# A change to a kernel

A Trainium2 kernel in raw Bass. Each change is traced through the code before it is run; then its result is given, and at the end why.

## The inputs

From the reference program:

~~~python
D_MODEL = 1024
BATCH = 1
SEQ = 256
DEPTH = 2
N_A_LAYERS = DEPTH // 2
N_B_LAYERS = DEPTH - N_A_LAYERS
MIX_W = D_MODEL
MEM_LEN = 256
MEM_HEADS = 4
MEM_HEAD_DIM = 64
MEM_W = MEM_HEADS * MEM_HEAD_DIM
SEQ_MIX_W = MIX_W - MEM_W
HGRN_EXPAND = 128
HGRN_HEADS = SEQ_MIX_W // HGRN_EXPAND
HGRN_DK = HGRN_EXPAND
HGRN_DV = SEQ_MIX_W // HGRN_HEADS
HGRN_CHUNK = 64
SB_HEAD_DIM = 64
SB_HEADS = SEQ_MIX_W // SB_HEAD_DIM
SB_BLOCK = 128
A_IN_W = 4 * SEQ_MIX_W + MEM_W
B_IN_W = SEQ_MIX_W + MEM_W
N_GROUPS = 4
EXPERTS_PER_GROUP = 4
N_EXPERTS = N_GROUPS * EXPERTS_PER_GROUP
TOP_K_IN_GROUP = 2
D_EXPERT = 256
DEEPNORM_ALPHA = (2 * DEPTH) ** 0.25
DEEPNORM_BETA = (8 * DEPTH) ** -0.25
LN_EPS = 1e-5
RMS_EPS = 1e-6
DEPTH_2 = 1
N_MIXERS = 2
N_ATTN_LAYERS = (DEPTH_2 + N_MIXERS - 1) // N_MIXERS
N_SSM_LAYERS = DEPTH_2 // N_MIXERS
ATTN_HEAD_DIM = 64
ATTN_HEADS = D_MODEL // ATTN_HEAD_DIM
Q_BLOCK = 128
SSM_EXPAND = 2
SSM_D_INNER = SSM_EXPAND * D_MODEL
SSM_HEAD_DIM = 64
def setup_inputs(seed=0):
    out = dict(first_inputs(seed))
    for name, value in second_inputs(seed + 1).items():
        if name != "x":
            out[name + "_2"] = value
    return out
def setup_inputs(seed=0):
    import zlib
    import numpy as np
    out = dict(_drawn_inputs(seed))
    spreads = {}
    factors = {'mem': 3.185,
     'a_gnorm': 8.0,
     'w_mem_kv': 3.141,
     'b_group': 8.0,
     'b_router': 8.0,
     'ln_mix_b_2': 2.844,
     'ffn_conv_b_2': 8.0,
     'ln_ffn_b_2': 2.956,
     'ple_b_gate_2': 24.108}
    for name, (base, spread) in spreads.items():
        noise = np.random.default_rng([zlib.crc32(name.encode()), seed]).standard_normal(out[name].shape)
        drawn = base * np.exp(spread * noise) if base else spread * noise
        out[name] = __import__('jax').numpy.asarray(drawn.astype(out[name].dtype))
    for name, factor in factors.items():
        out[name] = (out[name] * factor).astype(out[name].dtype)
    return out
~~~

## The kernel

This version passes the check below. Parts that the changes do not touch are left out, as marked.

~~~python
import math
from contextlib import ExitStack
import concourse.bass as bass
from concourse import mybir
F32 = mybir.dt.float32
F32R = mybir.dt.float32r
I32 = mybir.dt.int32
I8 = mybir.dt.int8
ALU = mybir.AluOpType
ACT = mybir.ActivationFunctionType
AX = mybir.AxisListType.X
P = 128
D = 1024
T = 256
TB = T // P
KC = D // P
# ... lines 17 to 27 left out
ALPHA = 4 ** 0.25
ALPHA_2 = 2 ** 0.25
LN_EPS = 1e-5
# ... lines 31 to 36 left out
AHEAD = 3
LEVELS = (64, 32, 16, 8, 4, 2, 1)
# ... lines 39 to 43 left out
AT = {}
_at = 0
for _name, _k in _sizes:
    AT[_name] = _at
# ... lines 48 to 53 left out
PER_G = len(GROUP_ORDER)
# ... lines 55 to 61 stand in the diff
def _unit(name, h, n, banks, who):
    UNITS[name] = (h, n, banks, who)
    _order.append(name)
# ... lines 65 to 72 left out
_unit("MV0", AT["MV0"], 1, [2], "a")
# ... lines 74 to 80 stand in the diff
    _unit(_name, AT["B_KQ"] + _j, 1, [(3, 0, 1, 0, 1, 0, 1)[_j]], "v")
# ... lines 82 to 90 left out
def drained_by(name, who):
    upto = _order[:_order.index(name) + 1]
    return sum(who in UNITS[u][3] for u in upto)
def free_waits(name):
    i = _order.index(name)
    last = {}
# ... lines 97 to 102 left out
        self.eng, self.sem, self.n, self.dyn = eng, sem, 0, None
    def did(self, ins):
        ins.then_inc(self.sem, 1)
        self.n += 1
        return ins
    def settle(self, but=0):
        n = self.n - but
        self.eng.wait_ge(self.sem, n if self.dyn is None else self.dyn + n)
    def link(self, ins):
        self.did(ins)
        self.settle()
    def enter(self, i, per):
        self.dyn, self.at, self.per = i * per, self.n, per
# ... lines 116 to 118 left out
def build(nc, a, out, FAST_LIMIT=0):
    ctx = ExitStack()
    with ctx:
        def sb(name, shape, dt=F32):
            return ctx.enter_context(nc.sbuf_tensor(name, shape, dt))
        sems = {}
        def sem(name):
            if name not in sems:
                sems[name] = ctx.enter_context(nc.semaphore(name))
            return sems[name]
# ... lines 129 to 131 left out
        x_res = sb("x_res", [P, TB, D])
# ... lines 133 to 135 left out
        gain = sb("gain", [P, 2, D])
        mt_hi = sb("mt_hi", [P, KC, T], F32R)
        mt_lo = sb("mt_lo", [P, KC, T], F32R)
        perm = sb("perm", [P, TB, 2 * P], F32R)
# ... lines 140 to 142 left out
        mem_k = sb("mem_k", [P, 2, 2, T])
        mem_v = sb("mem_v", [P, 2, TB, MEM_W])
        ident = sb("ident", [P, P])
        ident_r = sb("ident_r", [P, P], F32R)
        zeros_r = sb("zeros_r", [P, P], F32R)
        ones = sb("ones", [P, P])
        neg_ones = sb("neg_ones", [P, P])
        before = sb("before", [P, P])
        upto = sb("upto", [P, P])
# ... lines 152 to 155 left out
        reset64 = sb("reset64", [P, 512])
# ... lines 157 to 165 stand in the diff
        f_bias = sb("f_bias", [P, 16])
        conv = sb("conv", [P, 4, FC])
        stats = sb("stats", [P, TB, 2, 6])
        mv = sb("mv", [P, TB, 2])
        var_eps = sb("var_eps", [P, 16])
        rstd = sb("rstd", [P, 16])
        peak = sb("peak", [P, 64])
        total = sb("total", [P, 16])
        rt = sb("rt", [P, 228])
        load_max = sb("load_max", [P, 1], I32)
        slot_gate = sb("slot_gate", [P, 2, 4])
        arena = sb("arena", [P, 9216])
        psum = ctx.enter_context(nc.psum_tensor("psum", [P, 8, 512], F32))
        def ar(at, *dims):
# ... lines 180 to 185 left out
            elif len(dims) == 3:
# ... lines 187 to 192 stand in the diff
        p_in_t = ar(8704, TB, 256)
        pp = [mem_k[:].rearrange("p l c t -> p (l c t)"), mem_v[:].rearrange("p l m c -> p (l m c)")]
        raw_in = [sem(f"raw_in{i}") for i in range(RING)]
        mem_in, small_in, gain_in = sem("mem_in"), sem("small_in"), sem("gain_in")
# ... lines 197 to 201 left out
        half_used = sem("half_used")
        drained_a, drained_v = sem("drained_a"), sem("drained_v")
        tr_done, tr_hi, tr_lo = sem("tr_done"), sem("tr_hi"), sem("tr_lo")
        small_h, small_l = sem("small_h"), sem("small_l")
        ln_done = sem("ln_done")
        var_ready, rstd_ready = sem("var_ready"), sem("rstd_ready")
# ... lines 208 to 211 left out
        def _(sp):
# ... lines 213 to 313 left out
            for half in range(2):
                for j in range(2):
# ... lines 316 to 322 stand in the diff
            for j in range(FC // 2):
# ... lines 324 to 441 left out
        def turned(b):
            return psum[:, 2 * b:2 * b + 2, :].rearrange("p c (k t) -> p c k t", t=P)
        r_log = rt[:, 0:40].rearrange("p (b e) -> p b e", b=2)
# ... lines 445 to 455 left out
        r_pos = rt[:, 192:204].rearrange("p (n g) -> p n g", g=4)
        r_i4 = rt[:, 208:216].rearrange("p (b e) -> p b e", b=2)
# ... lines 458 to 464 stand in the diff
            if dense:
# ... lines 466 to 470 left out
            return psum[:, 4 + 2 * b:6 + 2 * b, :].rearrange("p c (k t) -> p c k t", t=P)
# ... lines 472 to 479 stand in the diff
                return pe.matmul(o, l, r, start=start, stop=stop, skip_group_check=skip)
# ... lines 481 to 489 left out
            def fm_half(name, xh, xl, s=None, after=nothing):
                h, _, banks, _ = UNITS[name]
                free(name)
                if h:
                    pe.wait_ge(lo_split, h + 1)
                fm_products(h, banks[0], xh, xl, s, after)
# ... lines 496 to 561 left out
            def turn_block(s, n, b):
                pe.wait_ge(tr_lo, s)
                for k in range(KC):
                    if k % 4 == 0:
                        pe.wait_ge(ln_done, 4 * n + 2 * b + k // 4 + 1)
                    last = pe.transpose(turned(b)[:, k // 4, k % 4, :], x_res[:, b, P * k:P * k + P], ident[:])
                    if k % 4 == 3:
                        last.then_inc(tr_done, 1)
            def keep_busy(n, bank):
                for _ in range(n):
                    mm(psum[:, bank, :], zeros_r[:], zeros_r[:].rearrange("p (o n) -> p o n", o=1)
                       .to_broadcast([P, 4, P]), True, True)
# ... lines 574 to 585 left out
            turn(2, mixed, 0)
# ... lines 587 to 593 stand in the diff
                    pe.wait_ge(sem("x_ready"), decayed(st))
                else:
                    pe.wait_ge(drained_a, drained_by(f"A_Q{p}", "a"))
# ... lines 597 to 678 left out
            def project(s):
# ... lines 680 to 684 left out
                for b in range(TB):
                    free(f"O0{b}")
                    for half in range(2):
# ... lines 688 to 693 stand in the diff
                taken, chunks = (sem("b_taken"), B_CHUNK) if layer == 1 else (sem("fox_taken"), list(range(KC)))
                order = O_ROWS[layer][0] + O_ROWS[layer][1]
                for j in js:
                    for k in ks:
# ... lines 698 to 707 left out
                        if b and kk == 3:
                            last.then_inc(half_used, 1)
                return last
            def finish_projection(layer):
# ... lines 712 to 721 stand in the diff
                        split_ready(s + 2 * b + k // 4)
                    for i, x in enumerate((xt_hi, xt_lo)):
                        last = mm(psum[0:2 * n, bank, P * b:P * b + P], w[:, k, :, :].rearrange("p a e -> p (a e)"),
                                  x[:, k, P * b:P * b + P], k == 0 and i == 0, k == KC - 1 and i == 1)
# ... lines 726 to 773 stand in the diff
                    pe.wait_ge(s["perm_ready"], i + 1)
                    for q in range(2):
                        for b in range(TB):
# ... lines 777 to 782 stand in the diff
                        for k in range(2 * r, 2 * r + 2):
# ... lines 784 to 802 stand in the diff
# ... lines 803 to 821 left out
                def group(i, q, dense):
# ... lines 823 to 826 left out
                    def gate_up(j):
# ... lines 828 to 830 left out
                        for half in range(2):
# ... lines 832 to 834 left out
                            for b in range(nb):
                                for kk in range(4):
# ... lines 837 to 842 left out
                                    for n, (x, w) in enumerate(passes(xt_hi[:, k, ts], xt_lo[:, k, ts],
                                                                      wh[:, kk, :], wl[:, kk, :])):
# ... lines 845 to 850 stand in the diff
# ... lines 851 to 855 left out
                    def down(j):
# ... lines 857 to 875 left out
                        last.then_inc(half_used, 1)
# ... lines 877 to 884 stand in the diff
# ... lines 885 to 892 left out
# ... lines 893 to 898 stand in the diff
                    pe.wait_ge(s["xg_lo"], 4)
# ... lines 900 to 911 left out
                with pe.Else():
# ... lines 913 to 919 stand in the diff
# ... lines 920 to 1164 left out
        def _(act):
            own = Tally(act, sem("act_own"))
            done = [0]
            def fn(o, i, f, **kw):
                return act.activation(o, i, f, **kw)
            def round_to(upto):
                while done[0] < min(upto, HALVES):
                    h = done[0]
                    act.wait_ge(raw_in[h % RING], 32 * (h // RING + 1))
                    if h >= RING:
                        act.wait_ge(half_used, h - RING + 1)
                    fn(w_half(h, w_hi), w_half(h, raw), ACT.Copy).then_inc(hi_split, 1)
                    done[0] += 1
# ... lines 1178 to 1186 left out
            def split_block(s, b):
                for c in range(2):
                    act.wait_ge(tr_done, s + 2 * b + c + 1)
                    fn(of_block(xt_hi, b)[:, c, :, :], turned(b)[:, c, :, :], ACT.Copy).then_inc(tr_hi, 1)
            def copy_unit(name, dst, bank, scale=1.0, f=ACT.Copy):
                used(UNITS[name][0] + UNITS[name][1] - 1)
                fn(dst, psum[:, bank, 0:dst.free_size()], f, scale=scale).then_inc(drained_a, 1)
# ... lines 1194 to 1201 left out
            act.dma_start(small_w[:, 0:2, :], a["r_weights"]).then_inc(small_in, 16)
            act.dma_start(small_w[:, 2, 0:128], a["f_weights"]).then_inc(small_in, 16)
            act.dma_start(r_bias[:], a["r_bias"].rearrange("(o l) e -> o l e", o=1).to_broadcast([P, 2, 20]))\
# ... lines 1205 to 1210 stand in the diff
                return v[:, 2 * p:2 * p + 2, :].rearrange("p h t -> p (h t)")
            for j in range(3):
# ... lines 1213 to 1217 left out
                act.wait_ge(drained_v, j + 1)
                fn(k, k, ACT.Exp).then_inc(sem("k_ready"), 1)
# ... lines 1220 to 1226 stand in the diff
            for j in range(3):
# ... lines 1228 to 1283 left out
            round_to(AT["O0"] + 2)
# ... lines 1285 to 1305 stand in the diff
                    act.wait_ge(s["turned_perm"], i + 1)
                    fn(perm_t[:].rearrange("p q t -> p (q t)"), psum[:, 6, :], ACT.Copy).then_inc(s["perm_out"], 1)
                    for r in range(4):
# ... lines 1309 to 1318 stand in the diff
                    def rnd(upto):
# ... lines 1320 to 1356 left out
                    if not dense:
                        for c in range(2):
# ... lines 1359 to 1362 left out
                            fn(xt_hi[:, 4 * c:4 * c + 4, P * q:P * q + P], y_tile(c), ACT.Copy)\
# ... lines 1364 to 1369 stand in the diff
                        act.wait_ge(s["again_turned"], b + 1)
                        fn(of_block(xt_hi, b), again(b), ACT.Copy).then_inc(s["again_hi"], 1)
# ... lines 1372 to 1374 left out
                with act.Else():
# ... lines 1376 to 1389 stand in the diff
            round_to(AT["B_V"] + 4)
# ... lines 1391 to 1540 left out
        def _(dve):
# ... lines 1542 to 1557 left out
            def rest(o, whole, hi):
                return dve.tensor_tensor(o, whole, hi.bitcast(F32), ALU.subtract)
# ... lines 1560 to 1571 left out
            def split_block(s, b):
                for c in range(2):
                    dve.wait_ge(tr_hi, s + 2 * b + c + 1)
                    rest(of_block(xt_lo, b)[:, c, :, :], turned(b)[:, c, :, :], of_block(xt_hi, b)[:, c, :, :])\
                        .then_inc(tr_lo, 1)
            def copy_unit(name, dst, bank, scale=None, ahead=AHEAD):
                used(UNITS[name][0] + UNITS[name][1] - 1, ahead)
                src = psum[:, bank, 0:dst.free_size()]
                if scale is None:
                    ins = dve.tensor_copy(dst, src)
                else:
                    ins = dve.tensor_scalar(dst, src, scale, None, ALU.mult)
                ins.then_inc(drained_v, 1)
# ... lines 1585 to 1594 left out
            rest(w_lo[:, 0, HALF // 2:], raw[:, 0, HALF // 2:], w_hi[:, 0, HALF // 2:]).then_inc(lo_split, 1)
# ... lines 1596 to 1602 stand in the diff
            dve.tensor_scalar(c_pick[:], c_pick[:].bitcast(F32), -1.0, None, ALU.mult)\
                .then_inc(sem("pick_ready"), 1)
            for j in range(3):
# ... lines 1606 to 1609 left out
                dve.scalar_tensor_tensor(pair(hk, j), lf, math.log(HG_SCALE), psum[:, j, :], ALU.add, ALU.subtract)\
                    .then_inc(drained_v, 1)
                dve.tensor_tensor_scan(pair(hG, j), reset64[:], lf, 0.0, ALU.mult, ALU.add)\
                    .then_inc(sem("g_ready"), 1)
# ... lines 1614 to 1619 stand in the diff
                    last.then_inc(small_l, 1)
# ... lines 1621 to 1669 left out
            def a_merge(st):
# ... lines 1671 to 1682 left out
                else:
                    L = LEVELS[i]
# ... lines 1685 to 1690 left out
# ... lines 1691 to 1696 stand in the diff
# ... lines 1697 to 1766 left out
                def scale(b):
                    x, g = x_res[:, b, :], gain[:, 0, :]
                    src = x
                    if whole:
                        x, g = (v.rearrange("p (c n) -> p c n", c=2) for v in (x, g))
                        src = psum[:, 2 * b:2 * b + 2, :]
                    own.link(dve.scalar_tensor_tensor(x, src, mv[:, b, 0:1], g, ALU.subtract, ALU.mult))
                def shift(b):
                    dve.wait_ge(rstd_ready, first + b + 1)
                    for c in range(2):
                        cs = slice(512 * c, 512 * c + 512)
                        x = x_res[:, b, cs]
                        dve.scalar_tensor_tensor(x, x, rstd[:, b:b + 1], gain[:, 1, cs], ALU.mult, ALU.add)\
                            .then_inc(ln_done, 1)
# ... lines 1781 to 1805 left out
            def projected(layer):
                def ready(b):
                    h = AT[f"O{layer}"]
                    split_to(h + ((4, 6), (5, 5), (5, 5))[layer][b])
                    if b and layer == 2:
                        split_set(SETS["p"], n=2)
                    if b == 0:
                        dve.wait_ge(sem("o_done"), layer + 1)
                    else:
                        dve.wait_ge(half_used, h + 4)
                return ready
# ... lines 1817 to 1826 left out
            def place(layer, pair):
                for b in range(TB):
                    for q in range(2):
                        g = slice(q, q + 1) if pair is None else bass.ds(pair * 2 + q, 1)
# ... lines 1831 to 1858 stand in the diff
                own.link(dve.tensor_reduce(r_i4, r_t16.rearrange("p b g e -> p b e g"), AX, ALU.add))
                own.link(dve.tensor_reduce(r_m[:, 4, :], r_i4, AX, ALU.max))
                dve.tensor_tensor(r_e, r_i4, wide(r_m[:, 4, :]), ALU.subtract).then_inc(sem("expert_log"), 1)
                first_of(r_o1, r_i4, r_m[:, 4, :])
                dve.wait_ge(sem("group_exp"), layer + 1)
                own.link(dve.tensor_reduce(r_m[:, 2, :], r_g, AX, ALU.add))
                own.link(dve.reciprocal(r_m[:, 3, :], r_m[:, 2, :]))
                dve.wait_ge(sem("expert_exp"), layer + 1)
# ... lines 1867 to 1879 left out
                dve.nop().then_inc(sem("gated"), 1)
            def experts(layer):
# ... lines 1882 to 1888 stand in the diff
                        rest(xt_lo[:, 2 * r:2 * r + 2, :], slots_x(psum[:, 4 + r, :]),
                             xt_hi[:, 2 * r:2 * r + 2, :]).then_inc(s["xg_lo"], 1)
                def group(i, q, dense):
                    nb = TB if dense else 1
                    mark = [3 if q else START]
                    def spl(upto):
                        while mark[0] < upto:
                            h = base + mark[0]
                            dve.wait_ge(half_used, of_group(i, q, h - RING + 1, PER_G))
                            split_half(h, of_group(i, q, h + 1, PER_G))
                            mark[0] += 1
                    def used_g(n):
                        spl(n + 1 + AHEAD)
# ... lines 1902 to 1907 stand in the diff
# ... lines 1908 to 1915 left out
                    def h_rest(j):
                        dve.wait_ge(sem("ht_hi_ready"), of_group(i, q, e0 + j + 1, PER_GROUP))
# ... lines 1918 to 1923 stand in the diff
                    spl(8)
# ... lines 1925 to 1932 left out
                    if not dense:
                        for c in range(2):
                            dve.wait_ge(s["y_hi"], of_group(i, q, c + 1, 2))
                            rest(xt_lo[:, 4 * c:4 * c + 4, P * q:P * q + P], y_tile(c),
                                 xt_hi[:, 4 * c:4 * c + 4, P * q:P * q + P]).then_inc(s["y_lo"], 1)
# ... lines 1938 to 1943 stand in the diff
                        rest(of_block(xt_lo, b), again(b), of_block(xt_hi, b)).then_inc(s["again_lo"], 1)
# ... lines 1945 to 1953 left out
# ... lines 1954 to 1961 stand in the diff
# ... lines 1962 to 1998 left out
            for u in range(10):
                if u >= 2:
                    out_low(sem("b_hi"), sem("b_taken"), u - 2, B_CHUNK[u - 2])
                if u < 8:
                    maxima(u)
                    softplus(u)
                    if B_UNITS[u][0] == "M":
# ... lines 2006 to 2019 stand in the diff
            dve.scalar_tensor_tensor(f2, f1, -1.0, f1, ALU.mult, ALU.max).then_inc(sem("f_abs"), 1)
# ... lines 2021 to 2149 left out
_FULL = ["x", "mem", "a_w_in", "a_gnorm", "b_w_in", "w_kv_shared", "w_mem_kv", "w_o", "ln_mix_g", "ln_mix_b",
# ... lines 2151 to 2153 left out
def kernel(**inputs):
# ... lines 2155 to 2158 left out
    arrays = {n: np.ascontiguousarray(inputs[n]) for n in _FULL}
    def by_row(w):
        n = w.shape[-1]
        return np.ascontiguousarray(np.asarray(w).reshape(8, 128, n).transpose(1, 0, 2).reshape(128, 8 * n))
# ... lines 2163 to 2168 stand in the diff
    arrays["conv"] = np.ascontiguousarray(taps.reshape(4, 22, 128).transpose(2, 0, 1))
# ... lines 2170 to 2178 left out
~~~

## The check

Each version is built for the chip and then run in the instruction-level simulator with its race detector on. The run must end, and the outputs must be finite and agree with the reference within bounds. A version can fail by a data race, a semaphore race, a deadlock, NaN or inf, wrong values, a read of memory that it has not written, or a refusal by the build. The simulator fills memory that was never written with NaN and refuses most reads of bytes that still belong to an earlier tile. The race detector takes semaphore waits and drains, with what follows from them, as order. Queue order serves between TensorE's matmuls and transposes, except in the row-tile case below; on another engine it does not order a compute instruction's write after an earlier compute instruction's read, whatever the distance. It also counts as data races, when nothing orders them, two engines on one PSUM bank and 32-partition quadrant, reads included; two matmuls from different row tiles of one tiling mode into one bank and quadrant; and two Pool instructions in which different Q7 cores both read or both write the same 16 partitions, the cores being counted from each operand's start partition. A wait on an engine's compute instruction covers its earlier compute instructions. Most reads of SBUF or PSUM bytes last written under another tensor's name are refused, padding included.

## Change 1, to the kernel above

~~~diff
--- before.py
+++ after.py
@@ -55,7 +55,7 @@
 START = 2
 GATE_TILES = [(0, 0, 512), (0, 512, 512), (1, 0, 512), (1, 512, 256), (1, 768, 256)]
 GATE_BANK = [0, 1, 2, 3, 5]
-SETS = {"x": 0, "mem": 2, "O0": 4, "L0": 6, "L1": 10, "L2": 14, "L3": 18, "p": 22, "L4": 23, "L5": 27}
+SETS = {"x": 0, "mem": 2, "O0": 4, "L1": 6, "L3": 10, "p": 14, "L4": 15, "L5": 19}
 O_ROWS = {1: ((0, 1, 6, 7), (2, 3, 4, 5)), 2: ((0, 1, 2, 3), (4, 5, 6, 7))}
 UNITS = {}
 _order = []
@@ -74,7 +74,7 @@
 _unit("MV1", AT["MV1"], 1, [3], "a")
 _unit("O00", AT["O0"], 4, [0, 1], "v")
 _unit("O01", AT["O0"], 4, [2, 3], "v")
-_unit("MK1", AT["MK1"], 1, [4], "a")
+_unit("MK1", AT["MK1"], 1, [7], "a")
 _unit("B_V0", AT["B_V"], 2, [0, 2], "av")
 _unit("B_V1", AT["B_V"] + 2, 1, [1], "v")
 for _j, _name in enumerate(("B_K0", "B_Q0", "B_QM", "B_K1", "B_Q1", "B_K2", "B_Q2")):
@@ -157,9 +157,12 @@
         reset4 = sb("reset4", [P, 8])
         level_mask = sb("level_mask", [P, len(LEVELS) + 1, P], I8)
         neg_half = sb("neg_half", [P, 16])
-        r_w = sb("r_w", [P, 2, KC, 2, 20], F32R)
+        r_w = sb("r_w", [P, 2, KC, 20])
+        ln_fm = sb("ln_fm", [P, 2, 2, KC])
+        r_sums = sb("r_sums", [P, 2, 2, 20])
+        r_less = sb("r_less", [P, 2, 20])
+        r_more = sb("r_more", [P, 2, 20])
         f_w = sb("f_w", [P, KC, 2, 16], F32R)
-        r_both = sb("r_both", [P, 20])
         f_both = sb("f_both", [P, 16])
         c_pick = sb("c_pick", [P, 16], F32R)
         r_bias = sb("r_bias", [P, 2, 20])
@@ -187,6 +190,9 @@
                 v = v.rearrange("p (a b c) -> p a b c", a=dims[0], b=dims[1])
             return v
         small_w = ar(7680, 3, 160)
+        r_beta = ar(8192, 2, KC, 20)
+        x_hi, x_lo = (t[:].rearrange("p (b k) t -> p b (k t)", b=TB) for t in (mt_hi, mt_lo))
+        xt_raw = ar(0, KC, T)
         bias_sb, bias_fox = ar(1536, P), ar(1664, P)
         logits_t = ar(8192, T)
         pl_bias = ar(7680, D)
@@ -316,7 +322,7 @@
                     put(tm(a["attn_w_out_2"][0], 512 * j, half))
             put(rows(a["ple_w_proj_2"][0], 0))
             gains(a["ln_mix_g_2"][0], a["ln_mix_b_2"][0], 4)
-            sp.wait_ge(sem("logits"), 3)
+            sp.wait_ge(sem("logits"), 1)
             sp.dma_start(pl_bias, a["ple_b_gate_2"][0].rearrange("(o d) -> o d", o=1).to_broadcast([P, D]))\
                 .then_inc(sem("pl_bias_in"), 16)
             wu2 = a["ffn_w_up_2"][0]
@@ -458,7 +464,7 @@
         r_e2 = rt[:, 216:224].rearrange("p (b e) -> p b e", b=2)
         r_mx = rt[:, 224:225]
         MOE_SEMS = ("perm_ready", "turned_perm", "perm_out", "gathered", "xg_hi", "xg_lo", "y_sum", "y_hi",
-                    "y_lo", "slot_gates", "gates_out", "again_turned", "again_hi", "again_lo")
+                    "y_lo", "slot_gates", "again_turned", "again_hi", "again_lo")
         def of_group(i, q, n, per):
             return i * (2 * per) + (q * per + n)
         def h_bank(j, dense):
@@ -472,8 +478,7 @@
         def slots_x(v):
             return v.rearrange("p (k t) -> p k t", t=2 * P)
         def small_parts(part):
-            both = [(r_w[:, l, :, part, :], small_w[:, l, :].rearrange("p (k e) -> p k e", k=KC)) for l in range(2)]
-            return both + [(f_w[:, :, part, :], small_w[:, 2, 0:128].rearrange("p (k e) -> p k e", k=KC))]
+            return [(f_w[:, :, part, :], small_w[:, 2, 0:128].rearrange("p (k e) -> p k e", k=KC))]
         @block.tensor
         def _(pe):
             def mm(o, l, r, start, stop, skip=False):
@@ -587,7 +592,12 @@
             turn(3, mixed, 4)
             for j in range(3):
                 fm_half(f"A_Q{j}", xt_hi, xt_lo)
-            pe.wait_ge(tr_lo, 4)
+                if j == 1:
+                    pe.wait_ge(tr_lo, 4)
+                    pe.wait_ge(sem("r_sums_in"), 1)
+                    mm(psum[:, 5, 0:80], ones[:], r_sums[:].rearrange("p n l e -> p (n l e)"), True, True)\
+                        .then_inc(sem("r_summed"), 1)
+            pe.wait_ge(sem("r_sums_out"), 1)
             def a_step(st):
                 p, i = divmod(st, STEPS)
                 if i <= len(LEVELS):
@@ -688,6 +698,8 @@
                         split_ready(s + half)
                         for j in range(2):
                             last = tm_block(base + 2 * half + j, half, b, 2 * b + j, xt_hi, xt_lo)
+                        if b and half == 0:
+                            turn_raw(0, 0)
                     if b == 0:
                         last.then_inc(sem("o_done"), 1)
             def project_chunks(layer, ks, b, js=(0, 1)):
@@ -712,10 +724,24 @@
                 project_chunks(layer, O_ROWS[layer][1][3:], 0).then_inc(sem("o_done"), 1)
                 for j in range(2):
                     project_chunks(layer, O_ROWS[layer][1], 1, (j,))
+                    if layer == 1 and j == 0:
+                        turn_raw(1, 0)
                     if layer == 2 and j == 0:
                         pe.wait_ge(p_in, 16)
                         turn(SETS["p"], p_in_t, 0, n=2)
-            n_logits = [0]
+            def turn_raw(layer, b):
+                for c in range(2):
+                    pe.wait_ge(sem("sum_ready"), 4 * layer + 2 * b + c + 1)
+                    for k in range(4 * c, 4 * c + 4):
+                        last = pe.transpose(turned(b)[:, c, k % 4, :], x_res[:, b, P * k:P * k + P], ident[:])
+                    last.then_inc(sem("raw_turned"), 1)
+            def raw_logits(layer, b):
+                for k in range(KC):
+                    if k % 4 == 0:
+                        pe.wait_ge(sem("raw_out"), 4 * layer + 2 * b + k // 4 + 1)
+                    last = mm(psum[:, 4 + b, 0:20], xt_raw[:, k, P * b:P * b + P], r_w[:, layer, k, :],
+                              k == 0, k == KC - 1)
+                last.then_inc(sem("raw_logits"), 1)
             def logits_of(w, n, s, b, bank):
                 for k in range(KC):
                     if k % 4 == 0:
@@ -726,48 +752,38 @@
                 if b:
                     last.then_inc(sem("logits_t"), 1)
             def logits_back(n, both, bank):
-                n_logits[0] += 1
-                pe.wait_ge(sem("logits_copied"), n_logits[0])
+                pe.wait_ge(sem("logits_copied"), 1)
                 for b in range(TB):
                     last = mm(psum[:, bank, n * b:n * b + n], logits_t[0:2 * n, P * b:P * b + P], both[0:2 * n, :],
                               True, True)
                 last.then_inc(sem("logits"), 1)
             def start_sums(c):
                 for b in range(TB):
-                    for i, x in enumerate((mt_hi, mt_lo)):
-                        at = D * b + 512 * c
-                        mm(psum[:, 2 * b + c, :], ident_r[:], x[:].rearrange("p k t -> p (k t)")[:, at:at + 512],
-                           i == 0, False, skip=True)
+                    for i, x in enumerate((x_hi, x_lo)):
+                        mm(psum[:, 2 * b + c, :], ident_r[:], x[:, b, 512 * c:512 * c + 512], i == 0, False, skip=True)
             def experts(layer):
                 s = {n: sem(f"{n}{layer}") for n in MOE_SEMS}
                 base = AT[f"E{layer}"]
                 zeros_row = zeros_r[:].rearrange("p (o n) -> p o n", o=1).to_broadcast([P, 4, P])
-                t = SETS[f"L{2 * layer}"]
-                w = r_w[:, layer, :, :, :]
-                turn_block(t, 2 * layer, 0)
+                raw_logits(layer, 0)
                 if layer == 0:
-                    fm_half("MK1", mt_hi, mt_lo)
+                    def turn_within(share):
+                        if share == 0.5:
+                            turn_raw(0, 1)
+                    fm_half("MK1", mt_hi, mt_lo, None, turn_within)
                 else:
-                    keep_busy(14, 4)
-                logits_of(w, 20, t, 0, 6)
-                turn_block(t, 2 * layer, 1)
-                keep_busy(6, 5)
-                logits_of(w, 20, t, 1, 6)
-                keep_busy(3, 5)
-                logits_back(20, r_both, 6)
-                keep_busy(4, 5)
+                    turn_raw(1, 1)
+                    keep_busy(3, 0)
+                raw_logits(layer, 1)
+                keep_busy(8, 0)
                 pe.wait_ge(sem("group_ready"), layer + 1)
                 og = rt[:, 64:72]
-                mm(psum[:, 5, 0:4], before[:], og[:, 0:4], True, True)
-                mm(psum[:, 5, 4:8], ones[:], og[:, 0:4], True, False)
-                mm(psum[:, 5, 4:8], before[:], og[:, 4:8], False, True)
-                mm(psum[:, 5, 8:12], ones[:], og[:, 0:4], True, False)
-                mm(psum[:, 5, 8:12], ones[:], og[:, 4:8], False, True).then_inc(sem("counted"), 1)
-                if layer == 0:
-                    pe.wait_ge(drained_a, drained_by("MK1", "a"))
-                pe.wait_ge(sem("x_rest"), layer + 1)
-                start_sums(0)
-                start_sums(1)
+                mm(psum[:, 6, 0:4], before[:], og[:, 0:4], True, True)
+                mm(psum[:, 6, 4:8], ones[:], og[:, 0:4], True, False)
+                mm(psum[:, 6, 4:8], before[:], og[:, 4:8], False, True)
+                mm(psum[:, 6, 8:12], ones[:], og[:, 0:4], True, False)
+                mm(psum[:, 6, 8:12], ones[:], og[:, 4:8], False, True).then_inc(sem("counted"), 1)
+                keep_busy(8, 0)
                 pe.wait_ge(sem("placed"), layer + 1)
                 load = pe.value_load(load_max[0:1, 0:1], min_val=0, max_val=T)
                 def gather(i):
@@ -777,6 +793,7 @@
                             last = pe.transpose(psum[:, 6, T * q + P * b:T * q + P * b + P],
                                                 perm[:, b, P * q:P * q + P].bitcast(F32), ident[:])
                     last.then_inc(s["turned_perm"], 1)
+                    pe.wait_ge(sem("x_rest"), 2 * layer + 2)
                     for r in range(4):
                         if r == 2:
                             pe.wait_ge(s["perm_out"], i + 1)
@@ -784,19 +801,17 @@
                             o = psum[:, 4 + k // 2, T * (k % 2):T * (k % 2) + T]
                             n = 0
                             for b in range(TB):
-                                for x in (mt_hi, mt_lo):
-                                    xv = x[:].rearrange("p k t -> p (k t)")
-                                    last = mm(o, xv[:, D * b + P * k:D * b + P * k + P], perm[:, b, :],
-                                              n == 0, n == 3)
+                                for x in (x_hi, x_lo):
+                                    last = mm(o, x[:, b, P * k:P * k + P], perm[:, b, :], n == 0, n == 3)
                                     n += 1
                         last.then_inc(s["gathered"], 1)
                 def gates_of(i):
                     pe.wait_ge(sem("gated"), layer + 1)
-                    pe.wait_ge(s["xg_hi"], i * 4 + 2)
-                    pe.wait_ge(s["xg_lo"], i * 4 + 2)
+                    pe.wait_ge(s["xg_hi"], i * 4 + 4)
+                    pe.wait_ge(s["xg_lo"], i * 4 + 4)
                     for q in range(2):
                         for b in range(TB):
-                            last = mm(psum[:, 5, 4 * q:4 * q + 4], perm[:, b, P * q:P * q + P].bitcast(F32),
+                            last = mm(psum[:, 7, 4 * q:4 * q + 4], perm[:, b, P * q:P * q + P].bitcast(F32),
                                       r_gate[:, b, bass.ds(i * 2 + q, 1), :].rearrange("p a e -> p (a e)"),
                                       b == 0, b == 1)
                     last.then_inc(s["slot_gates"], 1)
@@ -845,6 +860,8 @@
                                         last = mm(psum[:, gu_bank(j, b), :], x, w, k == 0 and n == 0,
                                                   k == KC - 1 and n == 2)
                             last.then_inc(half_used, 1)
+                            if j == 1 and half == 0 and q == 0 and not dense:
+                                gates_of(i)
                     def turn_h(j):
                         pe.wait_ge(sem("h_ready"), of_group(i, q, e0 + j + 1, PER_GROUP))
                         for f in range(2):
@@ -877,8 +894,6 @@
                     gate_up(0)
                     if q and not dense:
                         scatter(i, 0)
-                    if q == 0 and not dense:
-                        pe.wait_ge(s["gates_out"], i + 1)
                     gate_up(1)
                     turn_h(0)
                     gate_up(2)
@@ -893,6 +908,8 @@
                     if q and not dense:
                         scatter(i, 1)
                 gather(0)
+                start_sums(0)
+                start_sums(1)
                 with pe.If(load > FAST_LIMIT):
                     pe.wait_ge(s["perm_out"], 1)
                     pe.wait_ge(s["xg_hi"], 4)
@@ -913,7 +930,6 @@
                     for i in range(PAIRS):
                         if i:
                             gather(i)
-                        gates_of(i)
                         for q in range(2):
                             group(i, q, False)
             pe.wait_ge(small_l, 1)
@@ -1205,6 +1221,7 @@
                 .then_inc(small_in, 16)
             act.dma_start(f_bias[:], a["attn_b_f_2"].to_broadcast([P, 16])).then_inc(small_in, 16)
             act.dma_start(conv[:], a["conv"]).then_inc(small_in, 16)
+            act.dma_start(ln_fm[:], a["ln_fm"]).then_inc(small_in, 16)
             act.dma_start(gain[:, 0, 0:SEQ_W], a["a_gnorm"].to_broadcast([P, SEQ_W])).then_inc(gnorm_in, 16)
             round_to(3)
             def pair(v, p):
@@ -1220,7 +1237,7 @@
                 if j == 0:
                     split_set(2)
                     split_set(3)
-                    act.wait_ge(small_in, 80)
+                    act.wait_ge(small_in, 96)
                     for v, w in small_parts(0):
                         last = fn(v, w, ACT.Copy)
                     last.then_inc(small_h, 1)
@@ -1285,21 +1302,26 @@
             def experts(layer):
                 base, e0 = AT[f"E{layer}"], 16 * layer
                 s = {n: sem(f"{n}{layer}") for n in MOE_SEMS}
-                def round_x():
-                    fn(mt_hi[:].rearrange("p k t -> p (k t)"), x_res[:].rearrange("p b d -> p (b d)"), ACT.Copy)\
-                        .then_inc(sem("x_rounded"), 1)
-                split_block(SETS[f"L{2 * layer}"], 0)
+                def raw_out(b):
+                    for c in range(2):
+                        act.wait_ge(sem("raw_turned"), 4 * layer + 2 * b + c + 1)
+                        fn(xt_raw[:, 4 * c:4 * c + 4, P * b:P * b + P], turned(b)[:, c, :, :], ACT.Copy)\
+                            .then_inc(sem("raw_out"), 1)
+                def round_x(b):
+                    act.wait_ge(ln_done, 8 * layer + 2 * b + 2)
+                    act.wait_ge(half_used, base)
+                    fn(x_hi[:, b, :], x_res[:, b, :], ACT.Copy).then_inc(sem("x_rounded"), 1)
+                raw_out(0)
+                round_to(base + 2)
                 if layer == 0:
-                    copy_unit("MK1", mem_k[:, 1, :, :].rearrange("p c t -> p (c t)"), 4)
-                split_block(SETS[f"L{2 * layer}"], 1)
-                round_x()
-                act.wait_ge(sem("logits_t"), layer + 1)
-                fn(logits_t[0:40, :], psum[0:40, 6, 0:T], ACT.Copy).then_inc(sem("logits_copied"), 1)
+                    raw_out(1)
+                    copy_unit("MK1", mem_k[:, 1, :, :].rearrange("p c t -> p (c t)"), 7)
+                    round_x(0)
+                else:
+                    round_x(0)
+                    raw_out(1)
                 round_to(base + 3)
-                act.wait_ge(sem("group_log"), layer + 1)
-                fn(rt[:, 40:48], rt[:, 40:48], ACT.Exp).then_inc(sem("group_exp"), 1)
-                act.wait_ge(sem("expert_log"), layer + 1)
-                fn(rt[:, 104:112], rt[:, 104:112], ACT.Exp).then_inc(sem("expert_exp"), 1)
+                round_x(1)
                 act.wait_ge(sem("placed"), layer + 1)
                 load = act.value_load(load_max[0:1, 0:1], min_val=0, max_val=T)
                 def gather(i):
@@ -1309,10 +1331,6 @@
                         act.wait_ge(s["gathered"], i * 4 + (r + 1))
                         fn(xt_hi[:, 2 * r:2 * r + 2, :], slots_x(psum[:, 4 + r, :]), ACT.Copy)\
                             .then_inc(s["xg_hi"], 1)
-                def gates_of(i):
-                    act.wait_ge(s["slot_gates"], i + 1)
-                    fn(slot_gate[:].rearrange("p q e -> p (q e)"), psum[:, 5, 0:8], ACT.Copy)\
-                        .then_inc(s["gates_out"], 1)
                 def group(i, q, dense):
                     nb = TB if dense else 1
                     mark = [3]
@@ -1364,6 +1382,10 @@
                                 .then_inc(s["y_hi"], 1)
                     rnd(PER_G + 3)
                 gather(0)
+                act.wait_ge(sem("group_log"), layer + 1)
+                fn(rt[:, 40:48], rt[:, 40:48], ACT.Exp).then_inc(sem("group_exp"), 1)
+                act.wait_ge(sem("expert_log"), layer + 1)
+                fn(rt[:, 104:112], rt[:, 104:112], ACT.Exp).then_inc(sem("expert_exp"), 1)
                 act.preload_act_table_set("silu_and_others")
                 with act.If(load > FAST_LIMIT):
                     for b in range(TB):
@@ -1376,14 +1398,13 @@
                     for i in range(PAIRS):
                         if i:
                             gather(i)
-                        gates_of(i)
                         for q in range(2):
                             group(i, q, False)
                 done[0] += GROUPS * PER_G
             split_set(4)
             split_set(5)
             copy_unit("MV1", mem_v[:, 1, :, :].rearrange("p m c -> p (m c)"), 3)
-            round_to(AT["O0"] + 7)
+            round_to(AT["O0"] + 5)
             experts(0)
             act.preload_act_table_set("natural_log_exp_and_others")
             split_block(SETS["L1"], 0)
@@ -1596,7 +1617,6 @@
             done[0] = 1
             split_set(1)
             split_to(3)
-            dve.tensor_tensor(r_both[0:40, :], ident[0:40, 0:20], ident[0:40, 20:40], ALU.add)
             dve.tensor_tensor(f_both[0:32, :], ident[0:32, 0:16], ident[0:32, 16:32], ALU.add)\
                 .then_inc(sem("both_ready"), 1)
             own.link(dve.tensor_tensor(c_pick[:], ident[:, 0:16], ident[:, 32:48], ALU.add))
@@ -1614,6 +1634,16 @@
                 if j == 0:
                     split_set(2)
                     split_set(3)
+                    dve.wait_ge(small_in, 96)
+                    whole_w = small_w[:, 0:2, :].rearrange("p l (k e) -> p l k e", k=KC)
+                    for o, part in ((r_w[:], 0), (r_beta, 1)):
+                        scale = ln_fm[:, :, part, :].rearrange("p l (k o) -> p l k o", o=1).to_broadcast([P, 2, KC, 20])
+                        own.did(dve.tensor_tensor(o, whole_w, scale, ALU.mult))
+                    own.settle()
+                    for n, v in enumerate((r_w[:], r_beta)):
+                        own.did(dve.tensor_reduce(r_sums[:, n, :, :], v.rearrange("p l k e -> p l e k"), AX, ALU.add))
+                    own.settle()
+                    dve.nop().then_inc(sem("r_sums_in"), 1)
                     dve.wait_ge(small_h, 1)
                     for (lo, whole), (hi, _) in zip(small_parts(1), small_parts(0)):
                         last = rest(lo, whole, hi)
@@ -1691,6 +1721,11 @@
             dve.wait_ge(consts, 2)
             a_logs(0)
             split_to(AT["A_Q"] + 3 + AHEAD)
+            dve.wait_ge(sem("r_summed"), 1)
+            summed_w = psum[:, 5, 0:80].rearrange("p (n l e) -> p n l e", n=2, l=2)
+            own.did(dve.tensor_scalar(r_less[:], summed_w[:, 0, :, :], -1.0, None, ALU.mult))
+            own.link(dve.tensor_tensor(r_more[:], summed_w[:, 1, :, :], r_bias[:], ALU.add))
+            dve.nop().then_inc(sem("r_sums_out"), 1)
             for n, h in enumerate(A_HALVES):
                 for st in range(3 * n, min(3 * n + 3, N_STEPS)):
                     if st + 1 < N_STEPS:
@@ -1831,28 +1866,75 @@
                         last = dve.tensor_scalar(perm[:, b, P * q:P * q + P], slot_no[:], r_pos[:, b, g],
                                                  r_og[:, b, g], ALU.is_equal, ALU.mult)
                 last.then_inc(sem(f"perm_ready{layer}"), 1)
-            def route(layer):
-                def x_rest():
-                    dve.wait_ge(sem("x_rounded"), layer + 1)
-                    rest(mt_lo[:].rearrange("p k t -> p (k t)"), x_res[:].rearrange("p b d -> p (b d)"),
-                         mt_hi[:].rearrange("p k t -> p (k t)")).then_inc(sem("x_rest"), 1)
-                x_rest()
-                dve.wait_ge(sem("logits"), layer + 1)
-                dve.wait_ge(small_in, 80)
-                own.link(dve.tensor_tensor(r_log, psum[:, 6, 0:40].rearrange("p (b e) -> p b e", b=2),
-                                           r_bias[:, layer, :].rearrange("p (o e) -> p o e", o=1)
-                                           .to_broadcast([P, 2, 20]), ALU.add))
+            def mix_norm(layer):
+                n, ready = 2 * layer, projected(layer)
+                sum_ready = sem("sum_ready")
+                def sums(b):
+                    for c in range(2):
+                        cs = slice(512 * c, 512 * c + 512)
+                        dve.scalar_tensor_tensor(x_res[:, b, cs], x_res[:, b, cs], ALPHA, psum[:, 2 * b + c, :],
+                                                 ALU.mult, ALU.add).then_inc(sum_ready, 1)
+                    for c in range(2):
+                        dve.wait_ge(sum_ready, 4 * layer + 2 * b + c + 1)
+                        own.did(dve.bn_stats(stats[:, b, c, :], x_res[:, b, 512 * c:512 * c + 512]))
+                    dve.nop().then_inc(drained_v, 1)
+                    own.settle()
+                    own.link(dve.bn_aggr(mv[:, b, :], stats[:, b, :, :].rearrange("p c s -> p (c s)")))
+                    dve.tensor_scalar(var_eps[:, b:b + 1], mv[:, b, 1:2], LN_EPS, None, ALU.add).then_inc(var_ready, 1)
+                def scale(b):
+                    dve.wait_ge(gain_in, 32 * (n + 1))
+                    dve.wait_ge(sem("raw_turned"), 4 * layer + 2 * b + 2)
+                    own.did(dve.scalar_tensor_tensor(x_res[:, b, :], x_res[:, b, :], mv[:, b, 0:1], gain[:, 0, :],
+                                                     ALU.subtract, ALU.mult))
+                def shift(b):
+                    dve.wait_ge(rstd_ready, 3 + 2 * n + b + 1)
+                    for c in range(2):
+                        cs = slice(512 * c, 512 * c + 512)
+                        dve.scalar_tensor_tensor(x_res[:, b, cs], x_res[:, b, cs], rstd[:, b:b + 1], gain[:, 1, cs],
+                                                 ALU.mult, ALU.add).then_inc(ln_done, 1)
+                def unscaled(b):
+                    dve.wait_ge(sem("raw_logits"), 2 * layer + b + 1)
+                    own.did(dve.scalar_tensor_tensor(r_log[:, b, :], r_less[:, layer, :], mv[:, b, 0:1],
+                                                     psum[:, 4 + b, 0:20], ALU.mult, ALU.add))
+                def scaled(b):
+                    dve.wait_ge(rstd_ready, 3 + 2 * n + b + 1)
+                    own.did(dve.scalar_tensor_tensor(r_log[:, b, :], r_log[:, b, :], rstd[:, b:b + 1],
+                                                     r_more[:, layer, :], ALU.mult, ALU.add))
+                ready(0)
+                sums(0)
+                scale(0)
+                own.settle()
+                shift(0)
+                ready(1)
+                sums(1)
+                scale(1)
+                unscaled(0)
+                unscaled(1)
+                own.settle(1)
+                scaled(0)
+                own.settle(1)
+                scaled(1)
+                own.settle()
+                choose_group(layer)
+                shift(1)
+                place_slots(layer)
+                for b in range(TB):
+                    dve.wait_ge(sem("x_rounded"), 2 * layer + b + 1)
+                    rest(x_lo[:, b, :], x_res[:, b, :], x_hi[:, b, :]).then_inc(sem("x_rest"), 1)
+            def choose_group(layer):
                 own.link(dve.tensor_reduce(r_m[:, 0, :], r_log[:, :, 0:4], AX, ALU.max))
                 dve.tensor_tensor(r_g, r_log[:, :, 0:4], wide(r_m[:, 0, :]), ALU.subtract)\
                     .then_inc(sem("group_log"), 1)
                 first_of(r_og, r_log[:, :, 0:4], r_m[:, 0, :])
                 dve.nop().then_inc(sem("group_ready"), 1)
+            def place_slots(layer):
                 dve.wait_ge(sem("counted"), layer + 1)
-                own.link(dve.tensor_copy(r_pos.rearrange("p n g -> p (n g)"), psum[:, 5, 0:12]))
+                own.link(dve.tensor_copy(r_pos.rearrange("p n g -> p (n g)"), psum[:, 6, 0:12]))
+                place(layer, None)
                 own.link(dve.tensor_reduce(r_mx, r_pos[:, 2, :], AX, ALU.max))
                 own.link(dve.tensor_copy(load_max[:], r_mx))
                 dve.nop().then_inc(sem("placed"), 1)
-                place(layer, None)
+            def weigh_experts(layer):
                 own.link(dve.tensor_tensor(
                     r_t16, r_log[:, :, 4:20].rearrange("p b (g e) -> p b g e", g=4),
                     r_og.rearrange("p b (g o) -> p b g o", o=1).to_broadcast([P, 2, 4, 4]), ALU.mult))
@@ -1882,7 +1964,6 @@
                 base, e0 = AT[f"E{layer}"], 16 * layer
                 s = {n: sem(f"{n}{layer}") for n in MOE_SEMS}
                 split_to(base + START)
-                load = dve.value_load(load_max[0:1, 0:1], min_val=0, max_val=T)
                 def gather(i):
                     for r in range(4):
                         dve.wait_ge(s["xg_hi"], i * 4 + (r + 1))
@@ -1902,6 +1983,9 @@
                         dve.wait_ge(half_used, of_group(i, q, base + n + 1, PER_G))
                     def gu_bank(j, b):
                         return 4 + 2 * (j % 2) + b if dense else 4 + j % 2
+                    def slot_gates():
+                        dve.wait_ge(s["slot_gates"], i + 1)
+                        own.link(dve.tensor_copy(slot_gate[:].rearrange("p q e -> p (q e)"), psum[:, 7, 0:8]))
                     def hidden(j):
                         used_g(G_AT[j] + 1)
                         dve.wait_ge(sem("silu_ready"), of_group(i, q, e0 + j + 1, PER_GROUP))
@@ -1918,6 +2002,9 @@
                         rest(ht_lo[:, j % 2, :, 0:P * nb],
                              psum[:, h_bank(j, dense), 0:2 * P * nb].rearrange("p (f t) -> p f t", f=2),
                              ht_hi[:, j % 2, :, 0:P * nb]).then_inc(sem("ht_lo_ready"), 1)
+                    if q == 0 and not dense:
+                        spl(6)
+                        slot_gates()
                     hidden(0)
                     hidden(1)
                     h_rest(0)
@@ -1938,6 +2025,8 @@
                     spl(PER_G + (START if q else 3))
                     assert mark[0] == PER_G + (START if q else 3)
                 gather(0)
+                weigh_experts(layer)
+                load = dve.value_load(load_max[0:1, 0:1], min_val=0, max_val=T)
                 with dve.If(load > FAST_LIMIT):
                     for b in range(TB):
                         dve.wait_ge(s["again_hi"], b + 1)
@@ -1954,8 +2043,7 @@
                 done[0] += GROUPS * PER_G
             split_set(4)
             split_set(5)
-            norm(0, ALPHA, projected(0), then=SETS["L0"], upto=AT["E0"] + 2)
-            route(0)
+            mix_norm(0)
             experts(0)
             norm(1, ALPHA, summed(0), whole=True, then=SETS["L1"], upto=AT["B_V"] + 4)
             copy_unit("B_V0", mixed[:, 1, 0:512], 2)
@@ -2006,14 +2094,13 @@
                         for hh in range(2):
                             mem_norm(2 * B_UNITS[u][1] + hh)
                 b_drain(u)
-            norm(2, ALPHA, projected(1), then=SETS["L2"], upto=AT["E1"] + 2)
-            route(1)
+            mix_norm(1)
             experts(1)
             norm(3, ALPHA, summed(1), whole=True, then=SETS["L3"], upto=AT["C_V"] + 4)
             f1, f2 = ar(4400, 32), ar(4432, 32)
-            dve.wait_ge(sem("logits_t"), 3)
+            dve.wait_ge(sem("logits_t"), 1)
             dve.tensor_copy(logits_t[0:32, :], psum[0:32, 4, 0:T]).then_inc(sem("logits_copied"), 1)
-            dve.wait_ge(sem("logits"), 3)
+            dve.wait_ge(sem("logits"), 1)
             own.link(dve.tensor_tensor(f1.rearrange("p (b h) -> p b h", b=2),
                                        psum[:, 4, 0:32].rearrange("p (b h) -> p b h", b=2),
                                        f_bias[:].rearrange("p (o h) -> p o h", o=1).to_broadcast([P, 2, 16]), ALU.add))
@@ -2163,6 +2250,8 @@
     router = [np.concatenate([np.asarray(inputs["w_group"][l]), np.asarray(inputs["w_router"][l])], axis=1)
               for l in range(2)]
     arrays["r_weights"] = np.ascontiguousarray(np.stack([by_row(r) for r in router], axis=1))
+    mix = np.stack([np.asarray(inputs["ln_mix_g"]), np.asarray(inputs["ln_mix_b"])], axis=1)
+    arrays["ln_fm"] = np.ascontiguousarray(mix.reshape(2, 2, 8, 128).transpose(3, 0, 1, 2))
     arrays["r_bias"] = np.concatenate([np.asarray(inputs["b_group"]), np.asarray(inputs["b_router"])], axis=1)
     arrays["f_weights"] = by_row(np.asarray(inputs["attn_w_in_2"])[0][:, 3 * 1024:])
     taps = np.concatenate([np.asarray(inputs["ffn_conv_w_2"])[0], np.asarray(inputs["ffn_conv_b_2"])], axis=0)
~~~

### Trace

1. Hunks in order.
- `SETS` loses L0 and L2. MK1 moves from bank 4 to bank 7.
- `r_w` becomes F32 [P,2,KC,20]. New: `ln_fm`, `r_sums`, `r_less`, `r_more`. `r_both` goes.
- New arena views: `r_beta` (8192), `xt_raw` (0..2047). `x_hi`/`x_lo` are views of `mt_hi`/`mt_lo`.
- SP waits `logits` 1 instead of 3. `gates_out` goes. `small_parts` keeps only `f_w`.
- PE: ones-matmul into bank 5; `turn_raw`, `raw_logits` (banks 4, 5); counts into bank 6; `start_sums` after `gather(0)`; gates into bank 7 inside `gate_up(1)`.
- ACT: `ln_fm` DMA, `small_in` 96, `raw_out`, per-block `round_x`, Exp after gather, no gate copy.
- DVE: folded weights, sums, `mix_norm`, `choose_group`, `place_slots`, `weigh_experts`, `slot_gates`. Host: `ln_fm`.

2. Set counts. x takes 0-1, mem 2-3, O0 4-5, L1 6-9, L3 10-13, p 14, L4 15-18, L5 19. The old p also took one count (22 to 23). The removed turns gave four counts each, so 10 becomes 6 and 18 becomes 10. The numbering agrees.

3. Weights. Host `mix.reshape(2, 2, 8, 128).transpose(3, 0, 1, 2)` gives element 128k+p at [p,l,part,k], as `by_row` does. Both multiplies are followed by `own.settle()`, the reductions by another, then `r_sums_in`. All `ones[:]` rows sum the partitions. The logit is ((−Σgw)·mean + Σxgw)·rstd + (Σβw + bias), the normalised product. `small_in` has six DMAs, so 96; both printed waits say 96. Waits in left-out lines are not visible. `r_beta` ends at 8512, beyond `small_w` (8160) and below `p_in_t` (8704).

4. Does the bank 5 matmul meet another user? It follows `wait_ge(tr_lo, 4)`, which covers the readers of `turn(3, mixed, 4)`. Before the change the A_Q matmuls ran ahead of that wait, so they did not lie on the banks it freed. PE then waits `r_sums_out` before `a_step`. DVE's wait for `r_summed` comes after `split_to(AT["A_Q"] + 3 + AHEAD)`; A_Q2 does not wait on `r_sums_out`, so PE can feed that split. No cycle.

5. Layer 0 order. PE: O00, `o_done`, O01 half 0, `turn_raw(0, 0)` waiting `sum_ready` 1 and 2. DVE: `ready(0)` needs `o_done`, sums raise 1 and 2, then `scale(0)` waits `raw_turned` 2. PE reaches that without DVE's later work. Transposes fill banks 0, 1, whose readers raised `sum_ready`; O01 is on 2, 3. ACT: `round_to(AT["O0"] + 5)`, `raw_out(0)`, `round_to(base + 2)`; this supplies DVE's `split_to(h+6)` in `ready(1)`, which precedes `sums(1)`. PE's MK1 then turns block 1 at share 0.5 with `sum_ready` 3, 4. Whether `fm_products` passes exactly 0.5 is in left-out lines.

6. Is x_res overwritten too early? `scale(b)` waits `raw_turned` for both chunks, and bn_stats was settled. `shift(0)` follows `own.settle()`; `shift(1)` follows the settle before `choose_group`. `ln_done` counts run 1..4 and 9..12; `round_x` waits 2, 4, 10, 12. `drained_v` is raised once per block, after the waits on `sum_ready`. The numbering `3 + 2 * n` for `rstd_ready` rests on an unprinted producer.

7. Same-engine hazards on `r_log`: `unscaled(0)`, `unscaled(1)`, `settle(1)`, so block 0 is complete before `scaled(0)`; the next `settle(1)` covers block 1; a full settle follows. The Trainium skill's VectorE page says queue order does not make a read after a write safe, and these waits supply the order.

8. Banks 4, 5, 7 at their new first use. `raw_logits(0, 0)` waits `raw_out`, an ACT increment after PE's own turns, which rest on DVE's `sum_ready`; earlier DVE and ACT reads of 4-7 are covered. MK1 follows on bank 7. Its ACT drain precedes `round_x(0)`, hence `x_rounded`, hence `x_rest`, which gather waits for. The removed `drained_a` wait is replaced by that chain.

9. mt_hi is overwritten by `round_x(0)`: does MK1 still read it? `act.wait_ge(half_used, base)` comes after MK1's half, so the reading is over. `x_lo` is written after `x_rounded`. View shapes: 4·256 = 1024 per block, the old flat index D·b.

10. Layer 1. `turn_raw(1, 0)` writes 0, 1 after `sum_ready` 5, 6; the remaining projection is on bank 3. `keep_busy(3, 0)` follows `raw_logits(1, 0)`, which waited both `raw_out` counts of block 0. ACT's `round_x(0)` before `raw_out(1)` needs `ln_done` 10 and `half_used` base; neither needs block 1's turn.

11. Counts and gather. Bank 6 counts are read by the linked copy before `placed`; PE overwrites bank 6 after `placed`. Perm is made before `placed`. Gather waits `x_rest` 2 or 4. `start_sums` writes 0-3 after ACT's `raw_out` reads; the `keep_busy` fills of bank 0 precede it, so the sums survive.

12. Gates. `gates_of` sits after gate_up(1) half 0 and waits `gated` and all four `xg_lo`, so bank 7's gather readers are finished. DVE copies and links. Could the wait stall? `spl(6)` reaches half base+5, needing `half_used` base+6−RING; PE has used three halves before `gates_of`, enough for RING of 3 or more. `weigh_experts` precedes the branch and waits ACT's Exps, placed after ACT's gather, which feeds DVE's gather without a cycle. The next writer of bank 7 after the copy is behind `h_ready`, a DVE increment later than the linked copy. The hidden-stage readers of `slot_gate` are left out; DVE readers are ordered by the link.

13. Is arena 0..2047 free? The mixers' arrays are dead once block 0's projection finishes. `bias_sb` and `bias_fox` (1536..1791) lie inside; their writer and its time are in left-out lines, so nothing printed shows a clobber.

14. `logits`, `logits_t` and `logits_copied` now serve only the fox product, so the waits of 1 agree. SBUF shrinks: `r_w` drops 320 words and `r_both` 20; 192 are added. DVE operands take at most one PSUM tensor.

15. No printed line gives a failure. The riskiest new access is `xt_raw` over the arena with its bias views; on the printed engines its order is closed by `act.wait_ge(sem("raw_turned"), ...)`. The remaining doubt is the unseen bias writer, the 0.5 share and unseen `small_in` waits. The forecast is that it passes.

Verdict before the run: it passes the check (chance of passing: 77 in 100).

### Result

The version deadlocked.

~~~text
DeadlockException: Deadlock detected!
simulate(): machine quiescent with 44 timeline(s) still parked — deadlock:
  core 0 I-10784: parked on SemWait { wait: SyncWait { sync_type: semaphore, id: 244, ant_name: Some("dve_own"), wait_mode: sem_ge_imm, wait_value: Some(76), wait_reg: None }, receive_overhead_ns: 7 }
  core 0 I-241: parked on SemWait { wait: SyncWait { sync_type: semaphore, id: 114, ant_name: Some("lo_split"), wait_mode: sem_ge_imm, wait_value: Some(72), wait_reg: None }, receive_overhead_ns: 0 }
  core 0 I-3541: parked on SemWait { wait: SyncWait { sync_type: semaphore, id: 123, ant_name: Some("ln_done"), wait_mode: sem_ge_imm, wait_value: Some(5), wait_reg: None }, receive_overhead_ns: 29 }
[cut]
~~~

## Trying a fix

The message, cut after three entries, shows DVE at `dve_own` >= 76. The `ln_done` >= 5 wait is PE's `turn_block` for L1, behind `norm(1)`; `lo_split` >= 72 is likely SP's refill. `Tally.did` raises `n` while the code is built, whichever branch runs. The new `own.link` in `slot_gates` sits only under `dve.Else()`, `q == 0 and not dense`, once per pair. If the dense branch runs, `n` has grown but the semaphore has not, so the next `settle` on `own` waits for increments nobody makes. A repair can complete the copy before `slot_gate` is read without counting it in `own`. The layer's `slot_gates` semaphore serves, with PE and DVE alternating: counts 2i+1 and 2i+2. Both layers use this helper; no other printed branch line counts in `own`.

~~~diff
--- before.py
+++ after.py
@@ -1985,6 +1985,8 @@
                         return 4 + 2 * (j % 2) + b if dense else 4 + j % 2
                     def slot_gates():
-                        dve.wait_ge(s["slot_gates"], i + 1)
-                        own.link(dve.tensor_copy(slot_gate[:].rearrange("p q e -> p (q e)"), psum[:, 7, 0:8]))
+                        dve.wait_ge(s["slot_gates"], 2 * i + 1)
+                        dve.tensor_copy(slot_gate[:].rearrange("p q e -> p (q e)"), psum[:, 7, 0:8])\
+                            .then_inc(s["slot_gates"], 1)
+                        dve.wait_ge(s["slot_gates"], 2 * i + 2)
                     def hidden(j):
                         used_g(G_AT[j] + 1)
~~~

`own.n` no longer depends on a branch, so the settle after the dense path can be met. No semaphore is added. PE's increment for the second pair follows DVE's copy of the first, because `gates_of` waits for that pair's `xg_lo`, which DVE raises later; the counts 1 to 4 therefore come in order. The remaining risk is a fault in the second layer or in left-out waits and arena users, which the deadlock hid. Chance of passing: 72 in 100.

The patched version passed the check.

The run confirms that taking the copy out of `own` ends the deadlock. The patch cures the fault and gives up no overlap or part of the change. If every layer took the dense branch, the new counts were never exercised; the patched version was not run on a chip. The cause's "sits only under `dve.Else()`" and its reading of `ln_done` rest partly on left-out lines: neither DVE's group calls nor the L1 call is printed.

## Why change 1 failed

A build-time total may be waited for only if every runtime path that reaches the wait makes at least that many increments; `self.n += 1` in `did` runs for both sides of a branch. Before the change ACT made this copy with `gates_out`, outside any tally. A chip taking the dense branch would also hang, because the wait is unsatisfiable; the Trainium skill's page on debugging hangs lists that as a cause.

The trace in hindsight. Step 12 went wrong. It visited the line and closed it with "DVE copies and links" and "DVE readers are ordered by the link", assuming the tally stays correct in a conditional region. On stalls it asked whether the waits could be met with the sparse path taken, not what the tally holds after the dense path.

The printed code showed the fault. The copy is guarded by `not dense`, and `with dve.If(load > FAST_LIMIT):` picks the path at run time. The lines `done[0] += GROUPS * PER_G` and the unconditional `own.settle()` in `mix_norm(1)` show build-time counters carried past the branch. Step 1 noted "`gates_out` goes", and no step asked why it had been separate.

Step 15's "No printed line gives a failure" is false, since the printed `own.link` under `not dense` gives one, and so is its forecast of a pass. Its riskiest access, `xt_raw`, was the wrong place: the patched version passes with it unchanged. The recounts of sets, `ln_done` values and SBUF words in the other steps hold.

To carry over. When an instruction that bumps a build-time tally moves into one side of a runtime branch, compare the tally's total after the branch with the increments made on each path. A semaphore counted and waited on only inside that side avoids the mismatch.
